# A change to a kernel

A Trainium2 kernel in Tile. Each change is traced through the code before it is run; then its result is given, and at the end why.

## The inputs

From the reference program:

~~~python
D_MODEL = 1024
BATCH = 1
SEQ = 1024
DEPTH = 1
HEAD_DIM = 64
N_Q_HEADS = 8
N_KV_HEADS = 2
Q_REP = N_Q_HEADS // N_KV_HEADS
ATTN_WIDTH = N_Q_HEADS * HEAD_DIM
KV_WIDTH = N_KV_HEADS * HEAD_DIM
WINDOW = 128
ATTN_BLOCK = 128
N_GMLP_GROUPS = 8
GMLP_WIDTH = D_MODEL - ATTN_WIDTH
GMLP_GROUP_DIM = GMLP_WIDTH // N_GMLP_GROUPS
CHUNK = 128
MIX_WIDTH = ATTN_WIDTH + GMLP_WIDTH
IN_WIDTH = ATTN_WIDTH + 2 * KV_WIDTH + 2 * GMLP_WIDTH
N_EXPERTS = 32
TOP_K = 4
D_FF = D_MODEL
SWIGLU_LIMIT = 7.0
SWIGLU_ALPHA = 1.702
MOE_BLOCK = 128
LN_EPS = 1e-5
DEEPNORM_ALPHA = (2.0 * DEPTH) ** 0.25
DEEPNORM_BETA = (8.0 * DEPTH) ** -0.25
NEG_INF = -1e30
kernel_name = "hybrid_swa_sink_gmlp_moe_deepnorm"
~~~

The reference program's inputs, by name, type and shape:

~~~text
x: float32 [1, 1024, 1024]
w_in: float32 [1, 1024, 1792]
b_in: float32 [1, 1792]
sinks: float32 [1, 8]
ln_v_g: float32 [1, 512]
ln_v_b: float32 [1, 512]
w_spatial: float32 [1, 8, 128, 128]
b_spatial: float32 [1, 8, 128]
w_out: float32 [1, 1024, 1024]
b_out: float32 [1, 1024]
ln1_g: float32 [1, 1024]
ln1_b: float32 [1, 1024]
w_router: float32 [1, 1024, 32]
b_router: float32 [1, 32]
w_gate: float32 [1, 32, 1024, 1024]
b_gate: float32 [1, 32, 1024]
w_up: float32 [1, 32, 1024, 1024]
b_up: float32 [1, 32, 1024]
w_down: float32 [1, 32, 1024, 1024]
b_down: float32 [1, 32, 1024]
ln2_g: float32 [1, 1024]
ln2_b: float32 [1, 1024]
~~~

## The kernel

This version passes the check below. Parts that the changes do not touch are left out, as marked.

~~~python
import math
from contextlib import ExitStack
import concourse.bass as bass
import concourse.tile as tile
from concourse import mybir
from concourse._compat import with_exitstack
F32 = mybir.dt.float32
F32R = mybir.dt.float32r
F16 = mybir.dt.float16
I32 = mybir.dt.int32
AF = mybir.ActivationFunctionType
OP = mybir.AluOpType
AX = mybir.AxisListType
PSUM = bass.MemoryType.PSUM
# ... lines 15 to 45 left out
class Layer:
# ... lines 47 to 109 left out
    def mixer(self):
# ... lines 111 to 118 left out
        with ExitStack() as right:
            def pool(n):
                return right.enter_context(tc.tile_pool(name=n, bufs=1, side="right"))
            self.pl = pool("pl")
            with ExitStack() as main:
                self.px, self.pwt = (main.enter_context(tc.tile_pool(name=n, bufs=1, side="right")) for n in ("px", "pwt"))
                raw = ExitStack()
                self.prw = raw.enter_context(tc.tile_pool(name="prw", bufs=1, side="right"))
                self.project(raw)
        self.pb = self.left.enter_context(tc.tile_pool(name="pb", bufs=1))
# ... lines 129 to 132 left out
    def project(self, raw):
        tc, nc, a = self.tc, self.nc, self.a
        px, pl, pwt, prw, ps = self.px, self.pl, self.pwt, self.prw, self.ps
# ... lines 136 to 166 left out
        def t_mm(i):
            h = seq[i][0]
            (wh, wl), = W.pop(i)
            pt = ps.tile([128, 512], F32, name="psp", bufs=2)
# ... lines 171 to 175 left out
        def t_out(i, pt):
# ... lines 177 to 185 left out
            elif pc == "v":
                vt = pl.tile([128, 4, 128], F32, name="vt", bufs=1)
                nc.scalar.activation(vt.rearrange("p a b -> p (a b)"), pt, AF.Identity, bias=self.bT[:, c:c + 1])
                def back():
                    pv = ps.tile([128, 4, 128], F32, name="pst", bufs=2)
# ... lines 191 to 196 left out
        def m_block(i, t, w):
            h, pc = seq[i]
            b, n = 4 * h + t, int(pc[1])
            pm = ps.tile([128, 512], F32, name="psp", bufs=2)
# ... lines 201 to 232 left out
        slots = {}
# ... lines 234 to 315 left out
    def stages(self):
        nc, a, p, ps = self.nc, self.a, self.pk, self.ps
# ... lines 318 to 327 left out
        def scores_mm(b, c):
            k0 = max(b - 1, 0) * 128
            nk = 256 if b else 128
            pp = PS[b, c] = ps.tile([128, 2, 256], F32, name="psc", bufs=2)
# ... lines 332 to 363 left out
        def turn(b):
            s = P.pop(b)
            for i, kb in blocks(b):
                for z in range(2):
                    pp = ps.tile([128, 4, 128], F32, name="pst", bufs=2)
# ... lines 369 to 376 left out
        def attend_mm(b):
            mh, ml = mixed(b)
            po = PS[b] = ps.tile([128, 4, 128], F32, name="pso", bufs=2)
# ... lines 380 to 388 left out
        def gate(b):
            mh, ml = mixed(b)
            pg = ps.tile([128, 4, 128], F32, name="pso", bufs=2)
# ... lines 392 to 407 left out
    def start_out(self):
        tc, nc, a = self.tc, self.nc, self.a
        pt = self.pt = self.left.enter_context(tc.tile_pool(name="pt", bufs=1))
# ... lines 411 to 420 left out
    def weights(self):
# ... lines 422 to 431 left out
        do = {"t": lambda: self.turn(1), "g": lambda: (self.gate(1), self.gate_cp(1)), "x": lambda: self.load_xb(0),
              "a": lambda: (self.attend_mm(1), self.attend_ml(1))}
        m = 0
        for c in WSEQ:
# ... lines 436 to 438 left out
            else:
                do[c]()
    def blocks(self):
        nc, a = self.nc, self.a
        pb, pt, ps = self.pb, self.pt, self.ps
# ... lines 444 to 456 left out
        def out_mm(b, n, ks=(4, 5, 6, 7, 0, 1, 2, 3)):
            mh, ml = MX[b]
            if 4 in ks:
                PO[b, n] = ps.tile([128, 512], F32, name="psp", bufs=2)
            po = PO[b, n]
            for k in ks:
                nc.tensor.matmul(po, mh[:, k], woh[n][:, k], start=(k == 4), stop=False)
                nc.tensor.matmul(po, ml[:, k], woh[n][:, k], start=False, stop=False)
                nc.tensor.matmul(po, mh[:, k], wol[n][:, k], start=False, stop=(k == 3))
        def out_add(b, n):
# ... lines 467 to 510 left out
        def route1(b, ns=(0, 1)):
# ... lines 512 to 515 left out
            for n in ns:
                pp = ps.tile([128, 4, 128], F32, name="psc", bufs=2)
# ... lines 518 to 521 left out
        def route2(b):
            hT = H.pop(b)
            pp = PL[b] = ps.tile([128, 512], F32, name="pst", bufs=2)
# ... lines 525 to 535 left out
        def route3a(b):
            p2 = ps.tile([128, 512], F32, name="psc", bufs=2)
# ... lines 538 to 559 left out
        def route4a(b):
            mk = self.M[:, b]
            p3 = P3[b] = ps.tile([128, 512], F32, name="pst", bufs=2)
            nc.tensor.matmul(p3[:, :32], self.below, mk, start=True, stop=False)
            nc.tensor.matmul(p3[:, :32], self.ones16, self.cum[:, b], start=False, stop=True)
        def route4b(b):
            route4p(b)
            route4g(b)
        def route4p(b):
            gt = TK[b][0]
            sk = pb.tile([128, 96], F16, name="sk", bufs=3)
            TK[b] = gt, sk
            nc.vector.scalar_tensor_tensor(sk[:, 0:32], P3.pop(b)[:, :32], 1.0, self.M[:, b], op0=OP.add, op1=OP.mult)
        def route4g(b):
            gt, sk = TK[b]
            TK[b] = sk
            nc.vector.reciprocal(gt[:, 34:35], gt[:, 33:34])
            nc.vector.scalar_tensor_tensor(gt[:, 0:32], gt[:, 0:32], gt[:, 34:35], self.M[:, b], op0=OP.mult, op1=OP.mult)
            nc.vector.tensor_copy(sk[:, 32:64], gt[:, 0:32])
            nc.vector.tensor_sub(gt[:, 0:32], gt[:, 0:32], sk[:, 32:64])
            nc.vector.tensor_scalar(sk[:, 64:96], gt[:, 0:32], G2S, None, op0=OP.mult)
        def early_p(b):
            sk = TK[b][1]
            nc.vector.tensor_tensor(self.prod[:, 0], sk[:, None, 0:32].to_broadcast([128, 2, NE]), self.SR, op=OP.mult)
            nc.vector.tensor_reduce(self.PE[:, b], self.prod[:, 0], axis=AX.X, op=OP.max)
        def early_g(b):
            sk = TK[b]
            for k in range(2):
                nc.vector.tensor_tensor(self.prod[:, k], sk[:, None, 32 + 32 * k:64 + 32 * k].to_broadcast([128, 2, NE]), self.SR,
                                        op=OP.mult)
            with nc.allow_low_precision(reason="one term of each sum differs from zero"):
                for k in range(2):
                    nc.vector.tensor_reduce(self.VE[:, b, :, 2 + k], self.prod[:, k], axis=AX.X, op=OP.add)
        def route5(b):
            p4 = ps.tile([128, 1024], F16, name="pst", bufs=2)
            nc.tensor.transpose(p4[:96, :128], TK.pop(b), self.iden16)
            nc.vector.tensor_copy(self.TS[:, b], p4[:96, :128])
        s = self
        xb_mul(0)
        xb_add(0)
        def do(f, blk, *x):
            if 0 <= blk < NB:
                f(blk, *x)
        for b in range(NB - 1):
            if b:
                for c in (0, 1):
                    do(s.scores_mm, b + 1, c)
                for c in (0, 1):
                    do(s.scores_max, b + 1, c)
            do(norm1, b - 1)
            if b:
                do(xb_mul, b)
                do(xb_add, b)
                if b > 1:
                    do(s.attend_ml, b)
            do(route5, b - 3)
            do(route2, b - 2)
            if b:
                for c in (2, 3):
                    do(s.scores_mm, b + 1, c)
                for c in (2, 3):
                    do(s.scores_max, b + 1, c)
                do(s.exps, b + 1)
            do(route2b, b - 2)
            do(norm2, b - 1)
            do(out_mm, b, 0)
            do(out_add, b, 0)
            if b:
                do(s.weigh, b + 1)
            do(norm3, b - 1)
            do(route3, b - 2)
            if b == NB - 2:
                self.choose1(b - 2)
            if b:
                do(s.gate, b + 1)
            if b == 0 and "a" not in WSEQ:
                s.attend_mm(1)
                s.attend_ml(1)
            do(out_mm, b, 1)
            if b:
# ... lines 640 to 656 stand in the diff
                do(route4, b - 2)
            do(s.load_xb, b + 1)
        b = NB - 1
        self.held.close()
        norm1(b - 1)
        xb_mul(b)
        xb_add(b)
        self.open_raw()
        route5(b - 3)
        route3a(b - 2)
        route3b(b - 2)
        norm2(b - 1)
        route1(b - 1)
        norm3a(b - 1)
        out_add(b, 0)
        self.ahead(0, b - 2)
        norm3b(b - 1)
        out_mm(b, 1, (4, 5, 6, 7))
        route2(b - 1)
        route4a(b - 2)
        route2b(b - 1)
        route4p(b - 2)
        early_p(b - 2)
        out_mm(b, 1, (0, 1, 2, 3))
        self.out.close()
        self.open_more()
        self.loads()
        out_add(b, 1)
        route4g(b - 2)
        route3a(b - 1)
        norm1(b)
        route3b(b - 1)
        route4a(b - 1)
        route4p(b - 1)
        norm2(b)
        early_p(b - 1)
        route1(b, (0,))
        norm3a(b)
        route1(b, (1,))
        self.places(b - 2, b)
        norm3b(b)
        route2(b)
        route2b(b)
        route3a(b)
        route3b(b)
        route4a(b)
        route4p(b)
        early_p(b)
        self.places(b, b + 1, (0,))
        self.rows(0)
        self.places(b, b + 1, (1,))
        self.rows(1)
        for i in (b - 2, b - 1, b):
            if i > b - 2:
                route4g(i)
            early_g(i)
            route5(i)
        self.weights_of()
        for z in range(2):
            self.hi(0, z)
            self.lo(0, z)
            self.loads()
        for z in range(2):
            self.hi(1, z)
    def open_raw(self):
        p = self.praw = self.held.enter_context(self.tc.tile_pool(name="praw", bufs=1, side="right"))
        nc = self.nc
        self.RW = [p.tile([128, 4, 512], F32, name=f"raw{i}") for i in range(4)]
        self.WT = [p.tile([128, 2, 8, 512], F16, name="wsp0")]
        self.VE = p.tile([128, NB, 2, 4], F16, name="VE")
        nc.gpsimd.memset(self.VE[:, :, :, 1:2], 1.0)
        nc.gpsimd.iota(self.VE[:, :, :, 0:1], pattern=[[128, NB], [0, 2], [0, 1]], base=0, channel_multiplier=1,
                       allow_small_or_imprecise_dtypes=True)
        self.PE = p.tile([128, NB, 2], F16, name="PE")
        self.OHE = p.tile([128, NB, CAP[0] + CAP[1]], F16, name="ohe")
        self.SR = p.tile([128, 2, NE], F16, name="SR")
        self.prod = p.tile([128, 2, 2, NE], F16, name="prod")
        self.FL = p.tile([128, NFL], F32, name="FL")
        self.nfl = 0
        self.W, self.IDX, self.GW, self.XG, self.RP = {}, {}, {}, {}, {}
        pv = self.ps.tile([128, 512], F32, name="pst", bufs=2)
        for j in range(2):
            nc.tensor.matmul(pv[:, NE * j:NE * j + NE], self.sel[:32, 0, j:j + 1].to_broadcast([32, 128]), self.iden16[:32, :NE],
                             start=True, stop=True)
        nc.vector.tensor_copy(self.SR, pv[:, :2 * NE].rearrange("p (a e) -> p a e", e=NE))
        self.loads()
    def open_more(self):
        p = self.pr2 = self.held.enter_context(self.tc.tile_pool(name="pr2", bufs=1, side="right"))
        self.RW += [p.tile([128, 4, 512], F32, name=f"raw{i}") for i in range(4, 7)]
        self.WT += [p.tile([128, 2, 8, 512], F16, name=f"wsp{i}") for i in range(1, 3)]
        self.XT = [p.tile([128, 2 * D], F16, name=f"xg{i}") for i in range(2)]
        self.nxg = 0
    def choose1(self, b):
        nc = self.nc
        pr = self.pr = self.ps.tile([128, 512], F32, name="pso", bufs=2)
        nc.tensor.matmul(pr[:96, :NE], self.ones16[:, :96], self.cum[:, b], start=True, stop=True)
        for g in range(3):
            nc.tensor.matmul(pr[32 * g:32 * g + 32, 64:65], self.cum[:, b], self.ones16[:, 0:1], start=True, stop=True,
                             tile_position=(0, 32 * g))
    def choose2(self):
        nc, p, pr = self.nc, self.pk, self.pr
        t = self.pb.tile([128, 128], F32, name="lp", bufs=1)
        row, eq, w = t[:96, 0:32], t[:96, 32:64], t[:96, 64:68]
        self.chw = w
        nc.vector.tensor_copy(row, pr[:96, :NE])
        nc.vector.tensor_copy(w[:, 0:1], pr[:96, 64:65])
        nc.vector.scalar_tensor_tensor(eq, row, w[:, 0:1], self.tri, op0=OP.is_equal, op1=OP.mult)
        nc.vector.scalar_tensor_tensor(eq, row, w[:, 0:1], eq, op0=OP.is_gt, op1=OP.add, accum_out=w[:, 1:2])
        sel = self.sel = p.tile([96, 3, 2], F16, name="chs")
        nc.gpsimd.memset(sel, 0.0)
        for g in range(3):
            gs = slice(32 * g, 32 * g + 32)
            for i in range(2):
                nc.vector.tensor_scalar(sel[gs, g, i:i + 1], w[gs, 1:2], NE - 1.0 - i, None, op0=OP.is_equal)
# ... lines 771 to 777 stand in the diff
        nc.vector.scalar_tensor_tensor(w[:32, 2:3], sel[:32, 0, 0:1], 2.0, sel[:32, 0, 1:2], op0=OP.mult, op1=OP.add)
        self.bump = p.tile([32, 3, NE], F16, name="bump")
        for g in range(3):
            nc.vector.tensor_scalar(self.bump[:, g], self.iden[:32, :NE], w[:32, 2:3], -2048.0, op0=OP.mult, op1=OP.mult)
    def ahead(self, b0, b1):
        nc, n = self.nc, b1 - b0
        pv = self.ps.tile([128, 4, 128], F32, name="pso", bufs=2)
        for i in range(n):
            nc.tensor.matmul(pv[:, i // 4, 8 * (i % 4):8 * (i % 4) + 6], self.TS[:, b0 + i],
                             self.sel.rearrange("p a e -> p (a e)"), start=True, stop=True)
        for i in range(0, n, 4):
            m = min(4, n - i)
            v = pv[:, i // 4, :8 * m].rearrange("p (b q) -> p b q", q=8)
            bs = slice(b0 + i, b0 + i + m)
            nc.vector.tensor_copy(self.PE[:, bs], v[:, :, 0:2])
            for k in range(2):
                nc.scalar.copy(self.VE[:, bs, :, 2 + k], v[:, :, 2 + 2 * k:4 + 2 * k])
        self.places(b0, b1)
    def places(self, b0, b1, js=(0, 1)):
        nc, n = self.nc, b1 - b0
        for j in js:
            c, m = j * CAP[0], CAP[j]
            nc.vector.tensor_tensor(self.OHE[:, b0:b1, c:c + m], self.iota1[:, None, :m].to_broadcast([128, n, m]),
                                    self.PE[:, b0:b1, j:j + 1].to_broadcast([128, n, m]), op=OP.is_equal)
    def rows_mm(self, j, q):
        c, n = j * CAP[0], CAP[j]
        for b in range(NB):
            self.nc.tensor.matmul(self.RP[j][:n, q:q + 2], self.OHE[:, b, c:c + n], self.VE[:, b, j, q:q + 2],
                                  start=(b == 0), stop=(b == NB - 1))
    def rows(self, j):
        nc, m = self.nc, CAP[j]
        self.RP[j] = self.ps.tile([128, 512], F32, name="pso", bufs=2)
        self.rows_mm(j, 0)
        t = self.praw.tile([128, 4], F32, name="ixf", bufs=4)
        nc.vector.tensor_copy(t[:m, 0:2], self.RP[j][:m, 0:2])
        ix = self.IDX[j, 0] = self.praw.tile([128, 1], I32, name="ix", bufs=16)
        nc.vector.tensor_scalar(t[:m, 0:1], t[:m, 1:2], self.dummy[:m, 1:2], t[:m, 0:1], op0=OP.mult, op1=OP.add)
        nc.vector.tensor_scalar(ix[:m], t[:m, 0:1], self.dummy[:m, 0:1], None, op0=OP.add)
        self.gather(j, 0, m)
    def weights_of(self):
        nc, p = self.nc, self.praw
        for j in range(2):
            self.rows_mm(j, 2)
        for j in range(2):
            m = CAP[j]
            t = p.tile([128, 4], F32, name="ixf", bufs=4)
            nc.vector.tensor_copy(t[:m, 2:4], self.RP[j][:m, 2:4])
            gw = self.GW[j, 0] = p.tile([128, 1], F32, name="gw", bufs=16)
            nc.vector.tensor_scalar(gw[:m], t[:m, 3:4], 1.0 / G2S, t[:m, 2:3], op0=OP.mult, op1=OP.add)
    def index(self, j, o, m, src, v):
        nc, p = self.nc, self.praw
        t = p.tile([128, 4], F32, name="ixf", bufs=4)
        (nc.scalar.copy if v is nc.gpsimd else v.tensor_copy)(t[:m], src)
        ix = self.IDX[j, o] = p.tile([128, 1], I32, name="ix", bufs=16)
        v.tensor_scalar(t[:m, 0:1], t[:m, 1:2], self.dummy[:m, 1:2], t[:m, 0:1], op0=OP.mult, op1=OP.add)
        v.tensor_scalar(ix[:m], t[:m, 0:1], self.dummy[:m, 0:1], None, op0=OP.add)
        gw = self.GW[j, o] = p.tile([128, 1], F32, name="gw", bufs=16)
        v.tensor_scalar(gw[:m], t[:m, 3:4], 1.0 / G2S, t[:m, 2:3], op0=OP.mult, op1=OP.add)
    def gather(self, j, o, m):
        x = self.XG[j, o] = self.XT[self.nxg % 4]
        self.nxg += 1
        self.nc.gpsimd.indirect_dma_start(out=x[:m], out_offset=None, in_=self.htab,
                                          in_offset=bass.IndirectOffsetOnAxis(ap=self.IDX[j, o][:m], axis=0))
    def hi(self, i, z):
        if z == 0:
            self.W[i] = self.WT[i % 3]
        self.nc.scalar.activation(self.W[i][:, 0, 4 * z:4 * z + 4], self.RAW[i, z], AF.Copy, scale=WS)
    def lo(self, i, z):
        t = self.W[i][:, :, 4 * z:4 * z + 4]
        self.nc.vector.scalar_tensor_tensor(t[:, 1], self.RAW.pop((i, z)), WS, t[:, 0], op0=OP.mult, op1=OP.subtract,
                                            accum_out=self.FL[:, self.nfl:self.nfl + 1])
        self.nfl += 1
    def plan(self):
        pieces, at = self.pieces, self.at = [], {}
        for s in range(0, NE + 2, 2):
            if s == NE:
                pieces.append((None, 0, 0))
            prev = [("d", s - 2, 0), ("d", s - 2, 1), ("d", s - 1, 0), ("d", s - 1, 1)]
            for t, (j, hf) in enumerate(((s, 0), (s + 1, 0), (s, 1), (s + 1, 1))):
                if s == NE and t == 2:
# ... lines 858 to 878 left out
    def rank(self):
        nc, p, ps = self.nc, self.pm, self.psm
# ... lines 881 to 890 left out
        pr = ps.tile([128, 512], F32, name="pt", bufs=2)
# ... lines 892 to 907 left out
        pe = ps.tile([128, 512], F32, name="pt", bufs=2)
# ... lines 909 to 919 left out
        for g in range(2):
            pv = ps.tile([128, 4, 128], F32, name="pt", bufs=2)
# ... lines 922 to 926 left out
    def moe(self):
        tc, nc, a, pm, ps, pmm = self.tc, self.nc, self.a, self.pw, self.psm, self.pm
# ... lines 929 to 939 left out
        def rows_of(j):
            oh = OH.pop(j)
            pt = ps.tile([128, 512], F32, name="pt", bufs=2)
# ... lines 943 to 953 left out
        def xpose(j, o, m):
# ... lines 955 to 957 left out
            for z in range(2):
                pt = XP[j, o, z] = ps.tile([128, 8, 128], F16, name="pt", bufs=2)
# ... lines 960 to 965 left out
        pieces, at, BI, hi, lo = self.pieces, self.at, self.BI, self.hi, self.lo
# ... lines 967 to 978 left out
        def multiply(i):
# ... lines 980 to 983 left out
            for f, nf in groups(j):
                pt = ps.tile([128, 512], F32, name="p" + kind, bufs=2)
# ... lines 986 to 1026 left out
        def turn(j, o, m):
            for g in range(2):
                pt = YP[j, o, g] = ps.tile([128, 4, 128], F32, name="pt", bufs=2)
# ... lines 1030 to 1107 left out
    def rescue(self):
        tc, nc, a, pm = self.tc, self.nc, self.a, self.pm
        with tc.tile_pool(name="psq", bufs=1, space=PSUM) as ps:
            on = pm.tile([128, 128], F32, name="onesf")
            nc.gpsimd.memset(on, 1.0)
            pt = ps.tile([128, 512], F32, name="pa", bufs=1)
# ... lines 1114 to 1123 left out
        with tc.If(some > 0):
            with tc.tile_pool(name="rq", bufs=1) as p, tc.tile_pool(name="psq2", bufs=1, space=PSUM) as ps:
# ... lines 1126 to 1146 left out
                with tc.For_i(0, NE, 1) as j:
# ... lines 1148 to 1151 left out
                    at = p.tile([128, 1], F32, name="at")
# ... lines 1153 to 1157 left out
                    with tc.For_i(0, nk, 1):
                        self.block(p, ps, vj, pj, at, e, bi)
                self.norm_rows(*(p.tile([128, D], F32, name=n) for n in ("l2g", "l2b")))
                self.final()
    def block(self, p, ps, vj, pj, at, e, bi):
# ... lines 1163 to 1165 left out
        nc.vector.tensor_scalar(at, at, 128.0, None, op0=OP.add)
# ... lines 1167 to 1169 left out
        pt = ps.tile([128, 512], F32, name="pa", bufs=1)
# ... lines 1171 to 1182 left out
        def turn(src, name):
            dst = p.tile([128, NB, 128], F32, name=name)
            for g in range(2):
                pp = ps.tile([128, 4, 128], F32, name="pb", bufs=2)
# ... lines 1187 to 1190 left out
        def product(kind, hf, rhs, name):
            w = p.tile([128, 8, 512], F32, name="w", bufs=2)
            nc.sync.dma_start(w, a["w_" + kind][bass.ds(e, 1), hf].rearrange("o p k c -> p (o k) c"))
            pp = ps.tile([128, 4, 128], F32, name=name, bufs=1)
# ... lines 1195 to 1266 left out
    def run(self):
        tc = self.tc
        with tc.manual_schedule():
# ... lines 1270 to 1273 left out
            with ExitStack() as self.left:
                self.pk = self.left.enter_context(tc.tile_pool(name="pk", bufs=1))
                self.ps = self.left.enter_context(tc.tile_pool(name="psx", bufs=1, space=PSUM))
                self.mixer()
            with tc.tile_pool(name="pm", bufs=1) as self.pm:
                with tc.tile_pool(name="pw", bufs=1) as self.pw, tc.tile_pool(name="psm", bufs=1, space=PSUM) as self.psm:
                    self.moe()
                with tc.tile_pool(name="pf", bufs=1) as self.pf:
# ... lines 1282 to 1315 left out
    slots = np.full((3, 32, 3, NE), -1.0, np.float32)
# ... lines 1317 to 1333 left out
~~~

## The check

Each version is built for the chip and then run in the instruction-level simulator with its race detector on. The run must end, and the outputs must be finite and agree with the reference within bounds. A version can fail by a data race, a semaphore race, a deadlock, NaN or inf, wrong values, a read of memory that it has not written, or a refusal by the build. The simulator fills memory that was never written with NaN and refuses most reads of bytes that still belong to an earlier tile. Tile gives a tile its slot at its first write; tiles of one tag take their slots in the order in which the code first writes them, while other ready work may be reordered; a deadlock over slots is found when the kernel is built.

## Change 1, to the kernel above

~~~diff
--- before.py
+++ after.py
@@ -640,17 +640,18 @@
                 do(s.turn, b + 1)
                 do(s.gate_cp, b + 1)
             do(route1, b - 1)
+            do(out_add, b, 1)
             if b == NB - 2:
                 self.choose2()
-                self.chosen()
-            do(out_add, b, 1)
             if b:
                 do(s.attend_mm, b + 1)
             if b == NB - 2:
                 s.attend_ml(b + 1)
                 route2(b - 1)
                 route4a(b - 2)
-                out_mm(b + 1, 0)
+                out_mm(b + 1, 0, (4, 5, 6, 7))
+                self.chosen()
+                out_mm(b + 1, 0, (0, 1, 2, 3))
                 route2b(b - 1)
                 route4b(b - 2)
             else:
@@ -771,7 +772,7 @@
     def chosen(self):
         nc, p, ps = self.nc, self.base, self.ps
         w, sel = self.chw, self.sel
-        pe = ps.tile([128, 512], F32, name="pst", bufs=2)
+        pe = ps.tile([128, 512], F32, name="pso", bufs=2)
         nc.tensor.matmul(pe[0:1, 0:2], self.ecol, sel[:32, 0], start=True, stop=True)
         self.early = p.tile([1, 2], I32, name="early")
         nc.vector.tensor_copy(self.early, pe[0:1, 0:2])
~~~

### Trace

1. Diff, hunk by hunk.
 - Hunk 1a: `do(out_add, b, 1)` moves above `choose2()`, on every trip. It touches `PO[b, 1]` (tag `psp`).
 - Hunk 1b: `self.chosen()` leaves its place after `choose2()` and now sits between two halves of `out_mm(b + 1, 0, ...)`, only at b == NB - 2. It touches `self.chw` (tag `lp`), `sel`, `early`, `bump` and the open group in `PO[b+1, 0]`.
 - Hunk 2: `pe` changes tag from `pst` to `pso`, both `bufs=2`, same shape.

2. The trip. SEQ is 1024 and blocks are 128 wide, so NB = 8 and the special trip is b = 6. For b = 0..5 only `out_add` sits where the skipped `if` was; with the `if` false the order is the same as before. Only b = 6 changes.

3. `out_add(6, 1)` earlier: is `PO[6, 1]` complete? `do(out_mm, b, 1)` stands before `turn`, `gate_cp` and `route1`, so its matmuls with `stop=(k == 3)` are written first. The body of `out_add` is left out, but the only calls it overtakes are `choose2` and `chosen`, whose lines touch `pr`, `lp`, `sel`, `pe`, `early` and `bump`, none of them made by the out projection in printed code. The move holds.

4. Split `out_mm(7, 0)`. First call, ks (4,5,6,7): `if 4 in ks` makes the `psp` tile, and k = 4 carries `start`. Second call, ks (0,1,2,3): no new tile, `po = PO[b, n]`, and the last product at k = 3 carries `stop`. Joined, the order equals the default tuple, 24 matmuls, one start, one stop. `MX[7]` is read by indexing, not popped, so it survives the first call.

5. Does the matmul into `pe` with `start=True` spoil the open group? The Trainium skill's PSUM page says a first matmul clears written-bits over its own 2 KiB bank and quadrants only. `pe` is a 2 KiB `pso` tile and `PO[7, 0]` a 2 KiB `psp` tile, both live, hence in different banks. The sum of k = 4..7 survives.

6. Slots of `pso` on trip 6, in order of first write: `pr` (choose1) in A, `pg` (gate 7) in B, `po` (attend_mm 7) in B, `pe` in A. `po` needs `pg` finished; `gate(7)` comes before `attend_mm`. `pe` needs the last reads of `pr`, which are the two copies at the top of `choose2`; those come before `chosen`. Then `ahead` takes B after `attend_ml(7)`, `RP[0]` takes A after the copy into `early`, and `RP[1]` takes B after `ahead`'s copies. Both `RP` tiles live until `weights_of`, and no later printed `pso` request precedes that. No tile waits on a later reader.

7. `pst` loses one tile. `turn(7)`'s tiles precede; `PL[5]` and `P3[4]` then hold both slots until `route2b(5)` and `route4b(4)`. Does anything between want a third? `chosen` no longer does, and both `out_mm` halves use `psp`. After that come `route5(4)` and the `pv` of `open_raw`, once both have been read. With `pe` left in `pst` this place would have blocked; the new tag closes that.

8. `lp` has `bufs=1`, and `w` now has to live across `attend_mm`, `attend_ml`, `route2(5)`, `route4a(4)` and half of `out_mm`. Does one of them write a new `lp` tile? `route4a` and `out_mm` are printed in full and do not. `route2` shows only `hT` and `PL`; its remainder and the attend bodies are left out, so this cannot be fully closed. `route2b` and `route4b` come after `chosen`, as before, so a new `lp` there follows the last read of `w`.

9. Queue order. The Vector engine's copy into `early` waits for the `pe` matmul, which on TensorE stands behind twelve matmuls of k = 4..7. Those want `MX[7]`, produced by gate and attend work written before. Every wait points backwards in the written order, so no cycle appears. `sel` is complete before its matmul reads it: the memset and six `is_equal` writes are in `choose2`.

10. Later readers. `early` and `bump` are created in `chosen`; the printed places between old and new positions do not name them. `open_raw` uses `sel`, and no `loads` comes before trip 7. `pe[0:1, 0:2]` is read exactly where written, and the Vector engine may read PSUM into SBUF with these operands as before.

11. Weighing. No printed line gives a fault. The riskiest new access is the read of `w` in `chosen` after the longer gap; it is closed by `route2b(b - 1)` remaining after `self.chosen()`, apart from the unseen parts of `route2` and the attend functions. The forecast is a pass.

Verdict before the run: it passes the check (chance of passing: 88 in 100).

### Result

The version passed the check.

## Why change 1 passed

A near version deadlocked:

~~~text
DeadlockException: Deadlock detected!
Tile pst_3108 (needed by I-3109, InstMatmult from kernel.py::776) is waiting for a slot of tag 'pst' (without tag= or offset=, a tile's tag is its name) of pool 'psx' (bufs=2); all of that tag's slots are held by pst_3083, pst_3092.
If the tiles on a line above must be live at the same time, raise bufs= for their tag or give some of them another tag.
  line 1331, in kernel: with tile.TileContext(nc) as tc:
~~~

From that version to this one:

~~~diff
--- before.py
+++ after.py
@@ -773,5 +773,5 @@
         nc, p, ps = self.nc, self.base, self.ps
         w, sel = self.chw, self.sel
-        pe = ps.tile([128, 512], F32, name="pst", bufs=2)
+        pe = ps.tile([128, 512], F32, name="pso", bufs=2)
         nc.tensor.matmul(pe[0:1, 0:2], self.ecol, sel[:32, 0], start=True, stop=True)
         self.early = p.tile([1, 2], I32, name="early")
~~~

The easiest place to break is slot space in tag `pst`, which has `bufs=2`. On the trip b = 6, `route2(b - 1)` writes `PL[5]` and `route4a(b - 2)` writes `P3[4]`. Their readers, `route2b(b - 1)` and `route4b(b - 2)`, are written after `self.chosen()`. `route4p` shows the read of `P3`; the body of `route2b` is left out, so its read of `PL[5]` is likely.

The near version kept `pe` in `pst`. Its message says the matmul of `chosen` needs `pst_3108`, while `pst_3083` and `pst_3092` hold all slots; these two are likely `PL[5]` and `P3[4]`. `pe` could not get a slot until readers written later had run, and the copy `nc.vector.tensor_copy(self.early, pe[0:1, 0:2])` stands before those readers. The rule, from the message, is that a tile waits when `bufs` slots of its tag are all live.

The line that differs, `pe = ps.tile([128, 512], F32, name="pso", bufs=2)`, moves the request to a tag whose earlier tiles, `pr`, `pg` and the `po` of `attend_mm`, have their last reads in `choose2`, `gate` and `attend_ml` before `chosen` is reached. The third `pst` tile no longer exists there. The split of `out_mm` keeps one `start` at k = 4 and one `stop` at k = 3.

On a chip. No chip run of this version is shown, and a pass in the simulator leaves that open.

The trace in hindsight. Step 7 decided it: it named `PL[5]` and `P3[4]` as the two holders and said that `pe` left in `pst` would have blocked, which the near run confirms. Recounted: 24 matmuls in the full `out_mm`, twelve in its first half, six `is_equal` writes of `sel`. 

Steps 3, 6 and 8 rested partly on left-out bodies: `out_add`, the rest of `gate` and of `attend_mm`, `attend_ml` and the rest of `route2`. The pass settles for the simulator that `w` in tag `lp` survives until `chosen` reads it, and that `pso` has a slot for `pe`.

To carry over. When a call that requests a PSUM tile is moved between the writers and the readers of other tiles of the same tag, count the live tiles of that tag at the new place against `bufs`, and do the same for the tag it is moved to.
